# A change to a kernel

A Trainium2 kernel in Tile. Each change is traced through the code before it is run; then its result is given, and at the end why.

## The inputs

From the reference program:

~~~python
D_MODEL = 2048
BATCH = 1
SEQ = 1024
DEPTH = 1
PLE_DIM = 256
ATTN_WIDTH = D_MODEL // 2
POOL_WIDTH = D_MODEL - ATTN_WIDTH
HEAD_DIM = 64
N_HEADS = ATTN_WIDTH // HEAD_DIM
N_KV_HEADS = max(1, N_HEADS // 8)
KV_GROUP = N_HEADS // N_KV_HEADS
WINDOW = 128
BLOCK = WINDOW
POOL_WINDOWS = (2, 4, 8, 16)
N_POOL_GROUPS = len(POOL_WINDOWS)
POOL_GROUP_DIM = POOL_WIDTH // N_POOL_GROUPS
REL_BUCKETS = 32
REL_MAX_DIST = 128
LN_EPS = 1e-5
DEEPNORM_ALPHA = (2.0 * DEPTH) ** 0.25
DEEPNORM_BETA = (8.0 * DEPTH) ** -0.25
Q_COLS = N_HEADS * HEAD_DIM
KV_COLS = N_KV_HEADS * HEAD_DIM
SPLIT_SIZES = (Q_COLS, KV_COLS, KV_COLS, ATTN_WIDTH, POOL_WIDTH, POOL_WIDTH)
SPLIT_POINTS = tuple(int(c) for c in np.cumsum(SPLIT_SIZES)[:-1])
IN_COLS = int(sum(SPLIT_SIZES))
kernel_name = "hymba_swa_sink_pool_deepnorm"
_drawn_inputs = setup_inputs
def setup_inputs(seed: int = 0) -> dict:
    key = jax.random.key(seed)
    ks = jax.random.split(key, 14)
    f32 = jnp.float32
    x = jax.random.normal(ks[0], (BATCH, SEQ, D_MODEL), f32)
    p = jax.random.normal(ks[1], (DEPTH, BATCH, SEQ, PLE_DIM), f32)
    w_in = jax.random.normal(ks[2], (DEPTH, D_MODEL, IN_COLS), f32) * D_MODEL ** -0.5
    b_in = jax.random.normal(ks[3], (DEPTH, IN_COLS), f32) * 0.02
    w_out = jax.random.normal(ks[4], (DEPTH, D_MODEL, D_MODEL), f32) * (D_MODEL ** -0.5 * DEEPNORM_BETA)
    attn_sinks = jax.random.normal(ks[5], (DEPTH, N_HEADS), f32) * 0.5
    rel_bias = jax.random.normal(ks[6], (REL_BUCKETS, N_HEADS), f32) * 0.1
    w_pool = jax.random.normal(ks[7], (DEPTH, N_POOL_GROUPS, POOL_GROUP_DIM, POOL_GROUP_DIM), f32) * POOL_GROUP_DIM ** -0.5
    pool_scale = 1.0 + 0.1 * jax.random.normal(ks[8], (DEPTH, POOL_WIDTH), f32)
    w_ple = jax.random.normal(ks[9], (DEPTH, PLE_DIM, D_MODEL), f32) * PLE_DIM ** -0.5
    w_gate_ple = jax.random.normal(ks[10], (DEPTH, D_MODEL, D_MODEL), f32) * D_MODEL ** -0.5
    ln_gain = 1.0 + 0.02 * jax.random.normal(ks[11], (DEPTH, D_MODEL), f32)
    ln_bias = 0.02 * jax.random.normal(ks[12], (DEPTH, D_MODEL), f32)
    return {"x": x, "p": p, "w_in": w_in, "b_in": b_in, "w_out": w_out,
            "attn_sinks": attn_sinks, "rel_bias": rel_bias, "w_pool": w_pool,
            "pool_scale": pool_scale, "w_ple": w_ple, "w_gate_ple": w_gate_ple,
            "ln_gain": ln_gain, "ln_bias": ln_bias}
def setup_inputs(seed=0):
    import zlib
    import numpy as np
    out = dict(_drawn_inputs(seed))
    spreads = {}
    factors = {'b_in': 8.0,
     'attn_sinks': 61.315,
     'rel_bias': 26.333,
     'pool_scale': 3.58,
     'ln_gain': 8.44,
     'ln_bias': 8.442}
    for name, (base, spread) in spreads.items():
        noise = np.random.default_rng([zlib.crc32(name.encode()), seed]).standard_normal(out[name].shape)
        drawn = base * np.exp(spread * noise) if base else spread * noise
        out[name] = __import__('jax').numpy.asarray(drawn.astype(out[name].dtype))
    for name, factor in factors.items():
        out[name] = (out[name] * factor).astype(out[name].dtype)
    return out
~~~

## The kernel

This version passes the check below. Parts that the changes do not touch are left out, as marked.

~~~python
from contextlib import ExitStack
import numpy as np
import concourse.bass as bass
import concourse.tile as tile
from concourse import mybir
from concourse.masks import make_identity
F32 = mybir.dt.float32
F32R = mybir.dt.float32r
AF = mybir.ActivationFunctionType
ALU = mybir.AluOpType
PSUM = bass.MemoryType.PSUM
DRAM = bass.MemoryType.DRAM
P = 128
T = 512
H = 4 * P
D = 2048
NB = 16
ALPHA = 2.0 ** 0.25
EPS = 1e-5
NEG = -1e30
Q0, KB, VB, GA0, U0, GP0 = 0, 8, 9, 10, 18, 26
C_BIN, C_PS, C_G, C_B, C_SINK, C_HEAD, C_N = 0, 34, 42, 58, 74, 138, 202
UNITS = {"p1": "b11", "p2": "b21", "p6": "t2", "p5": "t1", "p7": "t3", "p3": "b22", "p4": "t4"}
ALONE = ("p1", "p2", "p6", "p5", "p7", "p3", "p4")
BESIDE = ("p1", "p2", "p5", "p6", "p7", "p3", "p4")
PLAIN = ("a11", "a12", "a21", "a22")
BANKS = ("qa", "qb"), ("qa", "qb"), ("sc", "sc")
F1, F2 = 768, 256
class Job:
    def __init__(self, w, b0, b1, half, first, done, tokens=2 * T, plain=False, ahead=None):
        self.ahead, self.filled = ahead, False
        self.w, self.b, self.half, self.first, self.done = w, (b0, b1), half, first, done
        self.tokens, self.plain = tokens, plain
class Layer:
    def __init__(self, ctx, tc, x, p, win, wgate, wout, wple, wpool, cst, rel, out):
        self.tc, self.nc = tc, tc.nc
        self.x, self.p, self.wple, self.wpool, self.rel, self.out = x, p, wple, wpool, rel, out
        self.win, self.wgate, self.wout = win, wgate, wout
        self.ctx = ctx
        self.dram = self.pool("dram", 1, space=DRAM)
        self.ps = self.pool("ps", 1, space=PSUM)
        self.fix = self.pool("fix", 1)
        self.sm = self.pool("sm", 3)
        self.wp = self.pool("w", 4)
        self.rp = self.pool("r", 5)
        self.sp = self.pool("s1", 2)
        self.clock = 0
        self.slot_n = T + 16
        self.todo = {}
        self.latest = {}
        self.n = 0
        self.cst = self.fix.tile([P, C_N], F32, name="cst")
        self.cst_src = cst
        self.groups, self.seq = [], []
        self.raw, self.unit, self.s1 = {}, {}, {}
        self.n_raw = self.n_split = self.n_used = 0
    def pool(self, n, b, ctx=None, **k):
        return (ctx or self.ctx).enter_context(self.tc.tile_pool(name=n, bufs=b, **k))
    def work_pool(self, n, b, ctx):
        return self.pool(n, b, ctx, side="right", reuse_waits="tile")
    def name(self, s):
        self.n += 1
        return f"{s}_{self.n}"
    def tile(self, pool, shape, tag, dt=F32, **k):
        return pool.tile(list(shape), dt, name=self.name(tag), tag=tag, **k)
    def slot(self, dt=F32):
        return self.tile(self.slots, [P, self.slot_n], "s", dt)
    def extra(self, dt=F32):
        return self.tile(self.extras, [P, T], "e", dt)
    def bank(self, tag, bufs, shape=(P, T)):
        return self.tile(self.ps, shape, tag, bufs=bufs)
    def scratch(self, s):
        n = self.name(s)
        return self.dram.tile([P, 2 * T], F32, name=n, tag=n)
    def c(self, i, n=1):
        return self.cst[:, i : i + n]
    def tt(self, out, a, b, op, eng=None):
        return (eng or self.nc.vector).tensor_tensor(out=out, in0=a, in1=b, op=op)
    def ident_act(self, out, a, bias=0.0, scale=1.0):
        self.nc.scalar.activation(out, a, AF.Identity, bias=bias, scale=scale)
    def lo(self, out, a, hi):
        self.tt(out, a, hi.bitcast(F32), ALU.subtract)
    def mark(self, engine, ins):
        self.latest[engine] = ins.ins
        return ins
    def load(self, out, src):
        self.nc.sync.dma_start(out=out, in_=src)
        return out
    def fetch(self, src, extra=False):
        s = self.extra() if extra else self.slot()
        return self.load(s[:, : src.shape[-1]], src)
    def split(self, src, extra=False):
        n = src.shape[-1]
        hi, lo = ((self.extra if extra else self.slot)(F32R)[:, :n] for _ in range(2))
        self.nc.scalar.copy(out=hi, in_=src)
        self.lo(lo, src, hi)
        return hi, lo
    def after(self, n, fn):
        self.todo.setdefault(self.clock + n, []).append(fn)
    def tick(self):
        self.clock += 1
        for fn in self.todo.pop(self.clock, []):
            fn()
    def later(self, n, fn):
        def run():
            with ExitStack() as ctx:
                for ins in self.latest.values():
                    ctx.enter_context(self.tc.issue_after(ins))
                fn()
        self.after(n, run)
    def drain(self):
        while self.todo:
            self.tick()
    def mm3(self, ps, w, x, start, stop):
        (wh, wl), (xh, xl) = w, x
        mm = self.nc.tensor.matmul
        mm(ps, wh, xh, start=start, stop=False, skip_group_check=True)
        mm(ps, wh, xl, start=False, stop=False, skip_group_check=True)
        mm(ps, wl, xh, start=False, stop=stop, skip_group_check=True)
    def add(self, *jobs):
        order = PLAIN if jobs[0].plain else ALONE if len(jobs) == 1 else BESIDE
        self.groups.append((jobs, order))
        self.seq += [(j, o) for o in order for j in jobs]
    def load_raw(self, job):
        if id(job) not in self.raw:
            self.raw[id(job)] = [self.tile(self.rp, [P, 2 * H], "raw") for _ in range(2)]
            for i in range(2):
                self.mark("SP", self.nc.sync.dma_start(out=self.raw[id(job)][i], in_=job.w[job.b[i], job.half]))
    def make_unit(self, i):
        job, o = self.seq[i]
        L, nc = self, self.nc
# ... lines 132 to 134 left out
        if o in ("p5", "p6") and id(job) not in self.s1:
            s1 = self.s1[id(job)] = self.tile(self.sp, [P, H], "s1")
            L.tt(s1, a21, a22, ALU.add)
            L.tt(a21, a11, a21, ALU.subtract)
            L.tt(a11, s1, a11, ALU.subtract)
            L.tt(a12, a12, a11, ALU.subtract)
        src = {"p1": a11, "p2": a12, "p5": self.s1.get(id(job)), "p6": a11, "p7": a21, "p3": a12, "p4": a22,
               "a11": a11, "a12": a12, "a21": a21, "a22": a22}[o]
        hi, lo = self.tile(self.wp, [P, H], "wh", F32R), self.tile(self.wp, [P, H], "wl", F32R)
        nc.scalar.copy(out=hi, in_=src)
        L.lo(lo, src, hi)
        self.unit[i] = (hi, lo)
        if o in ("p4", "a22"):
            self.raw[id(job)] = None
    def units_to(self, n):
        while self.n_split < min(n, len(self.seq)):
            self.make_unit(self.n_split)
            self.n_split += 1
    def take(self):
        i = self.n_used
        self.n_used += 1
        self.units_to(i + 4)
        return self.unit.pop(i)
    def split_unit(self, u, src):
        hi, lo = (self.tile(self.xp, [P, 4, self.F], f"{u}{s}", F32R) for s in "hl")
        n = 4 // len(src)
        for i, r in enumerate(src):
            h, l = ((t[:, n * i : n * i + n] if n > 1 else t[:, i]) for t in (hi, lo))
            self.nc.scalar.copy(out=h, in_=r)
            self.lo(l, r, h)
        self.x_set[u] = (hi, lo)
    def two(self):
        return self.tile(self.twos, [P, 2, self.F], "two")
    def set_from(self, get, F, keep=None, first=None):
        r = {}
        def fetch(u):
            h, k = int(u[2]) - 1, 2 * (int(u[1]) - 1)
            r[u] = [self.load(self.two(), get(h, k + i)) for i in range(2)]
        def sub(u, a, b, place):
            out = []
            for k in range(2):
                o = r[place][k] if place else self.two()
                self.tt(o, r[a][k], r[b][k], ALU.subtract)
                if keep:
                    self.load(keep[u][k], o)
                out.append(o)
            r[u] = out
        split = lambda u: self.split_unit(u, r[u])
        def begin():
            self.F = F
            if first:
                first(fetch)
                return
            for u in ("b11", "b21", "b12", "b22"):
                fetch(u)
        def s0():
            split("b11")
        def s1():
            split("b21")
            sub("t1", "b12", "b11", "b11")
        def s2():
            split("t1")
            sub("t2", "b22", "t1", None if keep else "t1")
        def s3():
            split("t2")
            sub("t3", "b22", "b12", "b12")
        def s4():
            split("t3")
            sub("t4", "b21", "t2", "b21")
        return [begin, s0, s1, s2, s3, s4, lambda: split("b22"), lambda: split("t4")]
    def set_kept(self, get, keep):
        r = {}
        def fetch(i):
            if i < 7:
                u = UNITS[BESIDE[i]]
                h, k = int(u[2:] or 1) - 1, 2 * (int(u[1]) - 1)
                r[u] = []
                for n in range(2):
                    src = keep[u][n] if u in keep else get(h, k + n)
                    r[u] += [self.fetch(src[:, m]) for m in range(2)]
        def step(i):
            u = UNITS[BESIDE[i]]
            self.split_unit(u, r.pop(u))
            fetch(i + 2)
        def begin():
            self.F = T
            fetch(0)
            fetch(1)
        return [begin] + [lambda i=i: step(i) for i in range(7)]
    def gather(self, dst, ps, first):
        if first:
            self.mark("ACT", self.nc.scalar.copy(out=dst, in_=ps))
        else:
            self.mark("DVE", self.tt(dst, dst, ps, ALU.add))
    def add_to(self, dst, ps, first):
        self.gather(dst, ps, False)
    def finished(self, job, i, t):
        if job.first is None or job.filled:
            job.done(job.b[i], t)
            return
        self.nc.gpsimd.dma_start(out=t, in_=job.first(job.b[i]), accum_op=ALU.add)
        if job.ahead:
            job.ahead(job.b[i])
        self.later(3, lambda: job.done(job.b[i], t))
    def run_group(self, g, steps=()):
        jobs, order = self.groups[g]
        ahead = [j for js, _ in self.groups[g + 1 : g + 2] for j in js]
        st = {}
        for i, job in enumerate(jobs):
            self.load_raw(job)
            st[job] = dict(tags=BANKS[i], out=[self.new_part(b) for b in job.b], filled=job.filled)
        for step in steps[:1]:
            step()
        for i, o in enumerate(order):
            for step in steps[i + 1 : i + 2]:
                step()
            for job in jobs:
                self.product(job, o, st[job])
                if i == (2 if len(jobs) + len(ahead) > 2 else 0) and job is jobs[-1]:
                    for j in ahead:
                        self.load_raw(j)
                self.tick()
    def product(self, job, o, s):
        c11, c12, c21, c22 = (t[:, h] for t in s["out"] for h in range(2))
        ta, tb = s["tags"]
        wh, wl = self.take()
        xh, xl = self.x_set[UNITS[o]]
        n = xh.shape[-1]
        if o in ("p1", "p2", "p5"):
            s[o] = self.bank(ta if o == "p1" else tb, 2)[:, :n]
        ps = s["p5" if o == "p3" else o if o in s else "p1"]
        for k in range(4):
            f = slice(k * P, (k + 1) * P)
            self.mm3(ps, (wh[:, f], wl[:, f]), (xh[:, k], xl[:, k]), k == 0 and o in s, k == 3)
        into = self.add_to if s["filled"] else self.gather
        if o in ("p1", "p2"):
            into(c11, ps, o == "p1")
        elif o == "p5":
            into(c22, ps, True)
        elif o == "p6":
            into(c12, ps, True)
        elif o == "p7":
            into(c22, ps, False)
        elif o == "p3":
            into(c12, ps, False)
        else:
            into(c21, ps, True)
            for i, t in enumerate(s["out"]):
                self.finished(job, i, t)
    def run_plain(self, g):
        (job,), order = self.groups[g]
        self.load_raw(job)
        for js, _ in self.groups[g + 1 : g + 2]:
            self.load_raw(js[0])
        for i in range(2):
            ps = self.bank(BANKS[0][i], 2)[:, :F2]
            for u in range(2):
                wh, wl = self.take()
                for k in range(4):
                    f = slice(k * P, (k + 1) * P)
                    self.mm3(ps, (wh[:, f], wl[:, f]), self.x_plain(4 * u + k), u + k == 0, u + k == 4)
                if u:
                    t = self.new_part(job.b[i])
                    self.add_to(t, ps, False)
                    job.done(job.b[i], t)
                self.tick()
    def k_build(self, g, src):
        nc = self.nc
        s, o = slice(64 * g, 64 * g + 64), slice(64 - 64 * g, 128 - 64 * g)
        for h in range(2):
            kf = src[h]
            self.ident_act(kf[s], kf[s], self.c(C_BIN + KB)[s])
            kh, kl = self.kk[h] = tuple(self.tile(self.kv, [P, T], f"k{i}{h}", F32R) for i in "hl")
            for d in (s, o):
                nc.scalar.copy(out=kh[d], in_=kf[s])
            for d in (s, o):
                self.lo(kl[d], kf[s], kh[s])
    def v_build(self, g, src):
        nc = self.nc
        def build(h):
            vf = src[h]
            ps = self.bank("tr", 1, (P, 4, 2, 64))
            for i in range(4):
                nc.tensor.transpose(ps[:, i].rearrange("p g d -> p (g d)"), vf[:, i * P : (i + 1) * P], self.ident)
            v = self.vv[h] = self.tile(self.kv, [P, 4, P], f"v{h}", F32R)
            nc.scalar.copy(out=v[:, :, 0:64], in_=ps[:, :, g])
            self.lo(v[:, :, 64:128], ps[:, :, g], v[:, :, 0:64])
        for h in range(2):
            self.ident_act(src[h], src[h], self.c(C_BIN + VB))
            self.after(2 + h, lambda h=h: build(h))
    def queries(self, j, c):
        self.ident_act(c, c, self.b8[:, j : j + 1], 0.125)
        self.load(self.qd[j], c.rearrange("p h t -> p (h t)"))
    def heads(self, h, j):
        nc, g = self.nc, j // 4
        st = self.tile(self.sm, [P, 64], "st")
        mx, neg, sk, den, rec = (st[:, 8 * i : 8 * i + 8] for i in range(5))
        qs, sc, pt, pv, pre, bias = [], {}, {}, {}, [], []
        def begin():
            rq = self.fetch(self.qd[j][:, h * T : h * T + T])
            bias.append(self.slot()[:, :T].rearrange("p (e k) -> p e k", e=2))
            self.load(bias[0], self.rel[j])
            qs.extend([self.slot(F32R), self.slot(F32R)])
            a, b = slice(0, 64), slice(64, 128)
            nc.scalar.copy(out=qs[0][a, :T], in_=rq[a, :T])
            self.lo(qs[0][b, :T], rq[a, :T], qs[0][a, :T])
            nc.scalar.copy(out=qs[1][b, :T], in_=rq[b, :T])
            self.lo(qs[1][a, :T], rq[b, :T], qs[1][b, :T])
        def k0(bq):
            return P if h == 0 and bq == 0 else 0
# ... lines 345 to 361 left out
        def shift(bq):
            f = slice(2 * bq, 2 * bq + 4)
            nc.vector.tensor_scalar(out=neg[:, f], in0=mx[:, f], scalar1=-1.0, scalar2=None, op0=ALU.mult)
            self.tt(sk[:, f], self.c(C_SINK + 8 * j + 2 * bq, 4), neg[:, f], ALU.add)
            nc.scalar.activation(sk[:, f], sk[:, f], AF.Exp)
# ... lines 367 to 429 left out
    def gate_ahead(self, j):
        self.got["ga", j] = [self.fetch(self.pre[j][:, h * T : h * T + T]) for h in range(2)]
    def gate_attn(self, j, c):
        nc = self.nc
        nc.scalar.activation(c, c, AF.Silu, bias=self.c(C_BIN + GA0 + j))
        for h, pre in enumerate(self.got.pop(("ga", j))):
            f = slice(h * T, h * T + T)
            self.tt(pre, pre, c[:, h], ALU.mult)
            self.load(self.cc[j // 2][:, j % 2, f], pre)
    def gate_pool(self, j, c):
        nc = self.nc
        nc.scalar.activation(c, c, AF.Silu, bias=self.c(C_BIN + GP0 + j))
        self.load(self.sgp[j], c.rearrange("p h t -> p (h t)"))
# ... lines 443 to 473 left out
    def mix(self, g):
        nc = self.nc
        wh, wl = (t.rearrange("p (k d) -> p k d", k=2) for t in self.got.pop(("wp", g)))
        gates = self.got.pop(("sg", g))
        for h in range(2):
            for e in range(2):
# ... lines 480 to 486 left out
                self.load(self.cc[4 + j // 2][:, j % 2, h * T : h * T + T], sg)
    def embed_in(self, r=None):
        if not r:
            r = [self.fetch(self.p[h][:, k]) for h in range(2) for k in range(2)]
            self.later(2, lambda: self.embed_in(r))
            return
        self.pp = {}
# ... lines 494 to 500 left out
    def embed_w(self, i):
        def make(r):
            self.we[i] = [t.rearrange("p (b k m) -> p b k m", b=2, k=2) for t in self.split(r)]
        if i < 8:
            r = self.fetch(self.wple[i // 2][:, (i % 2) * T : (i % 2) * T + T])
            self.later(2, lambda: make(r))
    def embed(self, j, c):
# ... lines 508 to 510 left out
        def rest(h):
            ps = self.bank("sc", 2)
            for k in range(2):
                self.mm3(ps, tuple(t[:, j % 2, k] for t in self.we[j // 2]), self.pp[h, k], k == 0, k == 1)
            xx = x[h]
            self.tt(c[:, h], c[:, h], ps, ALU.mult)
            nc.vector.scalar_tensor_tensor(out=c[:, h], in0=xx, scalar=ALPHA, in1=c[:, h], op0=ALU.mult, op1=ALU.add)
            if h:
                self.load(self.r[j], c.rearrange("p h t -> p (h t)"))
        for h in range(2):
            self.later(1 + 2 * (j % 2) + h, lambda h=h: rest(h))
        if j % 2:
            self.after(1, lambda: self.embed_w(j // 2 + 1))
    def embed_ahead(self, j):
        self.got["x", j] = [self.fetch(self.xb(h, j)) for h in range(2)]
    def xb(self, h, k):
        return self.x[h, k // 2][:, k % 2]
    def centre_weights(self, at, by):
        nc = self.nc
        cells = [(b, h) for b in range(NB) for h in range(2)]
        sums = self.fix.tile([P, 8, NB], F32, name="wsum")
        mean = self.fix.tile([P, 8], F32, name="wmean")
        now = []
        def fetch(b, h):
            now.append(self.load(self.tile(self.cw, [P, H], "cw"), self.wout[b, 0][:, h * H : h * H + H]))
        def add_up(b, h):
            k = now.pop().rearrange("p (k m) -> p k m", k=4)
            nc.vector.reduce_sum(sums[:, 4 * h : 4 * h + 4, b : b + 1], k, axis=mybir.AxisListType.X)
        def take_mean():
            nc.vector.reduce_sum(mean.rearrange("p (k b) -> p k b", b=1), sums, axis=mybir.AxisListType.X)
            nc.vector.tensor_scalar(out=mean, in0=mean, scalar1=1.0 / D, scalar2=None, op0=ALU.mult)
        def centre(b, h):
            w = now.pop()
            k = w.rearrange("p (k m) -> p k m", k=4)
            m = mean[:, 4 * h : 4 * h + 4].rearrange("p (k m) -> p k m", m=1).broadcast_to([P, 4, P])
            self.tt(k, k, m, ALU.subtract)
            self.load(self.wc[b, 0][:, h * H : h * H + H], w)
        for step in (add_up, centre):
            for c in cells:
                self.after(at, lambda c=c: fetch(*c))
                self.later(at + 2, lambda c=c, step=step: step(*c))
                at += by if step is centre else 2
            if step is add_up:
                self.later(at + 1, take_mean)
                at += 2
    def norm_begin(self, n, at, new):
        return dict(n=n, at=at, new=new, d={}, parts=[], cut=[(i, min(i + T, n)) for i in range(0, n, T)])
    def norm_square(self, L, j, d, wait=1):
        L["d"][j] = d
        last = len(L["d"]) == NB
        q = L["new"]("sq" if not L["parts"] else "q")
        self.nc.scalar.activation(q, d, AF.Square)
        if last or not L["parts"]:
            L["parts"].append(q)
        else:
            self.later(wait, lambda: self.tt(L["parts"][0], L["parts"][0], q, ALU.add))
    def norm_spread(self, L, out, w, src, scale=1.0):
        for i, e in L["cut"]:
            ps = self.bank("sc", 2)[:, : e - i]
            self.nc.tensor.matmul(ps, w, src[:, i:e], start=True, stop=True)
            self.nc.scalar.activation(out[:, i:e], ps, AF.Copy, scale=scale)
    def norm_scale(self, L):
        nc, n = self.nc, L["n"] // P
        ps = self.bank("pv", 1, (P, 16))
        st = self.tile(self.sm, [P, 64], "st")
        var, rstd = st[:, :n], st[:, 32 : 32 + n]
        for b in range(n):
            for i, a in enumerate(L["parts"]):
                nc.tensor.matmul(ps[:, b : b + 1], a[:, b * P : (b + 1) * P], self.ones[:, 0:1], start=i == 0,
                                 stop=i == len(L["parts"]) - 1, skip_group_check=True)
        nc.vector.tensor_scalar(out=var, in0=ps[:, :n], scalar1=1.0 / D, scalar2=EPS, op0=ALU.mult, op1=ALU.add)
        self.tt(rstd, var, self.mhalf[:, :n], ALU.pow, nc.gpsimd)
        dg = L["new"]("dg")
        for b in range(n):
            f = slice(b * P, b * P + P)
            nc.scalar.activation(dg[:, f], self.ident, AF.Copy, scale=rstd[:, b : b + 1])
        L["a"] = L["new"]("a")
        self.norm_spread(L, L["a"], self.ones, dg)
    def norm_out(self, L, j):
        d = L["d"].pop(j)
        self.tt(d, d, L["a"], ALU.mult)
        self.ident_act(d, d, self.c(C_B + j), self.c(C_G + j))
        for i, e in L["cut"]:
            h, f = divmod(L["at"] + i, T)
            self.load(self.out[h, j][:, f : f + e - i], d[:, i:e])
    def run(self):
        nc, tc, fix = self.nc, self.tc, self.fix
        self.cw = self.pool("cw", 1)
        warm = self.tile(self.cw, [P, H], "cw", F32R)[:, :256]
        nc.vector.memset(warm.bitcast(F32), 0.0)
        wps = self.bank("tr", 1)[:, :256]
        for i in range(14):
            nc.tensor.matmul(wps, warm[:, :P], warm, start=True, stop=True)
        hid = [self.scratch("h") for _ in range(34)]
        gat = [self.scratch("g") for _ in range(NB)]
# ... lines 606 to 608 left out
        self.r = [self.scratch("r") for _ in range(NB)]
        kvd = {b: self.scratch("kv") for b in (KB, VB)}
        co = [self.scratch("co") for _ in range(NB)]
        nm = self.scratch("nm")
        self.wc = {(b, 0): self.scratch("wc") for b in range(NB)}
        self.cc = [self.dram.tile([P, 2, 2 * T], F32, name=f"cc{i}", tag=f"cc{i}") for i in range(8)]
        kept = {u: [self.dram.tile([P, 2, T], F32, name=f"{u}{k}", tag=f"{u}{k}") for k in range(2)] for u in ("t1", "t2", "t3", "t4")}
        self.got = {}
        self.diff, self.we, self.kk, self.vv, self.x_set = {}, {}, {}, {}, {}
        win, wgate, wout = self.win, self.wgate, self.wout
        pairs = lambda b, n: [(b + 2 * i, b + 2 * i + 1) for i in range(n)]
        flat = lambda c: c.rearrange("p h t -> p (h t)")
        halves = lambda t: t.rearrange("p (h t) -> p h t", h=2)
        store = lambda w: hid if w is win else gat
        qkv = [(win, *p) for p in [(KB, VB)] + pairs(Q0, 4)]
        ga, gp, u = ([(win, *p) for p in pairs(b, 4)] for b in (GA0, GP0, U0))
        rest = gp + u + ga[:1] + [(wgate, *p) for p in pairs(0, 8)] + ga[1:]
        def keep(where):
            return lambda b, c: self.load(where[b], flat(c))
        def kept_part(where):
            return lambda b: halves(where[b])
        def finish(b, c):
            if b in (KB, VB):
                self.load(kvd[b], flat(c))
            else:
                self.queries(b - Q0, c)
        def consume(w):
            def done(b, c):
                if w is wgate:
                    self.embed(b, c)
                elif b >= GP0:
                    self.gate_pool(b - GP0, c)
                elif b >= U0:
                    self.pool_u(b - U0, c)
                else:
                    self.gate_attn(b - GA0, c)
            return done
        def jobs(todo, half, first, done, tokens=2 * T, ahead=None):
            return [Job(w, b0, b1, half, first(w), done(w), tokens, ahead=ahead) for w, b0, b1 in todo]
        s1 = jobs(qkv, 0, lambda w: None, lambda w: keep(hid))
        s2 = jobs(qkv, 1, lambda w: kept_part(hid), lambda w: finish)
        s2 += jobs(rest, 1, lambda w: None, lambda w: keep(store(w)))
        s3 = jobs(rest, 0, lambda w: kept_part(store(w)), consume)
        for j in s3:
            j.ahead = self.embed_ahead if j.w is wgate else (lambda b: self.gate_ahead(b - GA0)) if j.b[0] < U0 else None
        mixed = [(wout, *p) for p in pairs(0, 8)]
        centred = [(self.wc, *p) for p in pairs(0, 8)]
        s4 = jobs(mixed, 1, lambda w: kept_part(self.r), lambda w: lambda b, c: self.co_done(b, c))
        s5 = jobs(centred, 0, lambda w: lambda b: co[b][:, :F1].rearrange("p (h t) -> p h t", h=2), lambda w: lambda b, c: self.first_done(b, c), F1)
        for j in s5[-2:]:
            j.filled = True
        s6 = [Job(w, b0, b1, 0, None, lambda b, c: self.second_done(b, c), F2, plain=True) for w, b0, b1 in centred]
        self.add(*s1[:3])
        self.add(*s1[3:])
        for s in (s2, s3, s4, s5):
            self.add(*s[:2])
            for j in s[2:-2]:
                self.add(j)
            self.add(*s[-2:])
        for j in s6:
            self.add(j)
        n2, n3, n4, n5 = (len(s) - 2 for s in (s2, s3, s4, s5))
        most = ExitStack()
        self.xp = self.pool("x", 1, most, reuse_waits="tile")
        parts, work, over = ExitStack(), ExitStack(), ExitStack()
        pp = self.work_pool("p", 5, parts)
        p1 = self.work_pool("p1", 1, work)
        six = 5 * [pp] + [p1]
        def part_of_six(b):
            six.append(six.pop(0))
            return self.tile(six[-1], [P, 2, T], "part")
        self.new_part = part_of_six
        r1 = self.work_pool("r1", 1, work)
        self.twos = self.work_pool("twos", 9, work)
        xs = [lambda h, k, k0=k0: self.x[h, k0 + k] for k0 in (0, 4)]
        for job in s1[:3]:
            self.raw[id(job)] = [self.tile(self.rp if job is not s1[2] or i else r1, [P, 2 * H], "raw") for i in range(2)]
        def piece(job, t, f):
            self.load(self.raw[id(job)][t][:, f], job.w[job.b[t], job.half][:, f])
        lo, up, all_ = slice(0, H), slice(H, 2 * H), slice(0, 2 * H)
        def first(fetch):
            piece(s1[0], 0, lo)
            fetch("b11")
            piece(s1[1], 0, lo)
            piece(s1[2], 0, lo)
            piece(s1[0], 0, up)
            fetch("b21")
            piece(s1[1], 0, up)
            piece(s1[2], 0, up)
            fetch("b12")
            for job in s1[:3]:
                piece(job, 1, all_)
            fetch("b22")
            self.load(self.cst, self.cst_src)
            self.units_to(4)
        begin, *steps = self.set_from(xs[0], T, kept, first)
        begin()
        self.run_group(0, steps)
        self.ident = fix.tile([P, P], F32, name="ident")
        make_identity(nc, self.ident)
        self.ones = fix.tile([P, P], F32, name="ones")
        nc.gpsimd.memset(self.ones, 1.0)
        self.mhalf = fix.tile([P, 8], F32, name="mhalf")
        nc.gpsimd.memset(self.mhalf, -0.5)
        self.b8 = fix.tile([P, 8], F32, name="b8")
        nc.gpsimd.tensor_scalar(out=self.b8, in0=self.c(C_BIN, 8), scalar1=0.125, scalar2=1.0, op0=ALU.mult, op1=ALU.mult)
        begin, *steps = self.set_from(xs[1], T)
        begin()
        self.run_group(1)
        g = 2
        self.run_group(g, steps)
        work.close()
        work = ExitStack()
        self.new_part = lambda b: self.tile(pp, [P, 2, T], "part")
        self.slots = self.work_pool("slots", 16, work)
        self.kv = self.work_pool("kv", 1, over)
        def build_kv(b, build, group):
            src = [self.fetch(kvd[b][:, h * T : h * T + T]) for h in range(2)]
            self.later(2, lambda: build(group, src))
        t = 8
        self.after(4, lambda: build_kv(KB, self.k_build, 0))
        self.after(5, lambda: build_kv(VB, self.v_build, 0))
        for i in range(16):
            self.after(t + 9 * i, lambda i=i: self.heads(i % 2, i // 2))
        self.after(t + 63 + 8, lambda: build_kv(KB, self.k_build, 1))
        self.after(t + 63 + 22, lambda: build_kv(VB, self.v_build, 1))
        self.centre_weights(2, 3)
        begin, *steps = self.set_kept(xs[0], kept)
        for i in range(1, n2):
            if i == n2 - 1:
                begin()
# ... lines 740 to 742 left out
        for i in range(n3):
            if i == 3:
                over.close()
                over = ExitStack()
                self.extras = self.work_pool("e2", 6, over)
            if self.groups[g + i + 1][0][0].b[0] == 0 and i < n3 - 1:
                self.after(6, self.embed_in)
                self.after(7, lambda: self.embed_w(0))
            if i == n3 - 1:
                over.close()
                work.close()
                work = ExitStack()
                self.slots = self.work_pool("slots1", 4, work)
                self.twos = self.work_pool("twos1", 9, work)
                pooled()
            self.run_group(g + i, () if i else steps)
        g += n3
        half = F1 // 2
        attended, *make_attended = self.set_from(lambda h, k: self.cc[k][:, :, h * half : h * half + half], half)
        csum = []
        def co_done(b, c):
            self.load(co[b], flat(c))
            if b == 0:
                csum.append(self.tile(d0, [P, 2 * T], "csum", bufs=1))
                nc.scalar.copy(out=csum[0], in_=flat(c))
            else:
                self.tt(csum[0], csum[0], flat(c), ALU.add)
        self.co_done = co_done
        for i in range(n4):
            if i == 1:
                work.close()
                work = ExitStack()
                self.twos = self.work_pool("twos2", 8, work)
                d0 = self.work_pool("d0", 5, work)
            if i == n4 - 1:
                attended()
            self.run_group(g + i, () if i else make_pooled)
        g += n4
        most.close()
        tail = ExitStack()
        pool = lambda n, b: self.pool(n, b, tail, reuse_waits="tile")
        self.xp, lns, d2 = pool("x1", 1), pool("ln", 1), pool("d2", 6)
        filled = {}
        def new_d(b):
            if b in filled:
                return filled[b]
            if b < 5:
                return self.tile(d0, [P, 2, half], "d")
            if b >= 10:
                return self.tile(d2, [P, 2, half], "d")
            return self.tile(pp, [P, 2 * T], "part")[:, :F1].rearrange("p (h t) -> p h t", h=2)
        def take_mean():
            self.norm_spread(dict(cut=[(0, T), (T, 2 * T)]), csum[0], self.ones, csum[0], -1.0 / D)
            self.load(nm, csum[0])
        def less_mean(t, f):
            nc.gpsimd.dma_start(out=t, in_=nm[:, f], accum_op=ALU.add)
        for b in range(12, 16):
            filled[b] = self.tile(d2, [P, 2, half], "d")
        self.later(4, lambda: [self.load(flat(filled[b]), co[b][:, :F1]) for b in filled])
        self.later(5, take_mean)
        self.after(8, lambda: [less_mean(flat(filled[b]), slice(0, F1)) for b in filled])
        self.new_part = new_d
        one = self.norm_begin(F1, 0, lambda kind: self.tile(lns, [P, F1], "q" if kind == "dg" else kind, bufs=2 if kind in ("q", "dg") else 1))
        def first_done(b, c):
            if b in filled:
                self.norm_square(one, b, flat(c))
                return
            less_mean(flat(c), slice(0, F1))
            self.later(4, lambda: self.norm_square(one, b, flat(c)))
        self.first_done = first_done
        for i in range(n5):
            self.run_group(g + i, () if i else make_attended)
        g += n5
        hi, lo = ([self.tile(self.xp, [P, 4, half], f"{u}{s}", F32R).rearrange("p k t -> p (k t)") for u in ("b11", "b21")] for s in "hl")
        for k in range(4):
            r = self.load(self.two()[:, :, :F2], self.cc[k][:, :, F1:])
            f = slice((k % 2) * 2 * F2, (k % 2) * 2 * F2 + 2 * F2)
            h, l = (t[k // 2][:, f].rearrange("p (k t) -> p k t", k=2) for t in (hi, lo))
            nc.scalar.copy(out=h, in_=r)
            self.lo(l, r, h)
        self.x_plain = lambda k: tuple(t[k // 4][:, (k % 4) * F2 : (k % 4) * F2 + F2] for t in (hi, lo))
        cells = []
        def cell():
            if not cells:
                t = self.tile(self.xp, [P, 4, half], ("t1h", "t1l", "t2h", "t2l")[cell.n]).rearrange("p k t -> p (k t)")
                cells.extend(t[:, i * F2 : i * F2 + F2] for i in range(6))
                cell.n += 1
            return cells.pop(0)
        cell.n = 0
        d256 = [cell() for _ in range(NB)]
        for b, t in enumerate(d256):
            self.load(t, co[b][:, F1:])
        for b, t in enumerate(d256):
            less_mean(t, slice(F1, 2 * T))
        self.new_part = lambda b: d256[b]
        qs = [cell() for _ in range(4)]
        def new(kind):
            if kind == "q":
                qs.append(qs.pop(0))
                return qs[-1]
            return cell()
        two = self.norm_begin(F2, F1, new)
        self.second_done = lambda b, c: self.norm_square(two, b, c)
        self.later(4, lambda: self.norm_scale(one))
        for j in range(NB):
            self.later(5 + (2 * j) // 3, lambda j=j: self.norm_out(one, j))
        for i in range(8):
            self.run_plain(g + i)
        self.drain()
        self.norm_scale(two)
        for j in range(NB):
            self.norm_out(two, j)
        tail.close()
        work.close()
        parts.close()
def _bucket(d):
    large = 16 + (np.log(np.float32(max(d, 1)) / np.float32(16)) / np.float32(np.log(8.0)) * np.float32(16)).astype(np.int32)
    return d if d < 16 else min(int(large), 31)
def _blocks(w):
    return np.ascontiguousarray(w.reshape(2, 8, P, -1, P).transpose(3, 0, 2, 1, 4)).reshape(-1, 2, P, 1024)
def _layout(x, p, w_in, b_in, w_out, attn_sinks, rel_bias, w_pool, pool_scale, w_ple, w_gate_ple, ln_gain, ln_bias):
# ... lines 864 to 870 left out
    a["wpool"] = w_pool[0].reshape(2, 2, 2, P, 256).transpose(0, 3, 1, 2, 4).reshape(2, P, 1024)
    head = np.ones((4, 16), np.float32)
    for g in range(4):
        w = 2 << g
# ... lines 875 to 884 left out
def build(nc, tc, a, out):
    with ExitStack() as ctx:
        Layer(ctx, tc, a["x"], a["p"], a["win"], a["wgate"], a["wout"], a["wple"], a["wpool"], a["cst"], a["rel"], out).run()
def kernel(**inputs):
    import concourse.bacc as _bacc
    from concourse.bass_utils import run_bass_kernel_spmd as _run
    arrays = _layout(**{k: np.asarray(v) for k, v in inputs.items()})
    nc = _bacc.Bacc("TRN2", target_bir_lowering=False, num_devices=1, dynamic_dma_scratch_size=1024)
    a = {k: nc.dram_tensor(f"in_{k}", v.shape, F32, kind="ExternalInput").ap() for k, v in arrays.items()}
    out = nc.dram_tensor("out_0", (2, NB, P, T), F32, kind="ExternalOutput").ap()
    with tile.TileContext(nc) as tc:
        build(nc, tc, a, out)
    r = _run(nc, [{f"in_{k}": v for k, v in arrays.items()}], core_ids=[0])
    o = r.results[0]["out_0"]
    return np.ascontiguousarray(o.transpose(0, 3, 1, 2)).reshape(1, 1024, D)
~~~

## The check

Each version is built for the chip and then run in the instruction-level simulator with its race detector on. The run must end, and the outputs must be finite and agree with the reference within bounds. A version can fail by a data race, a semaphore race, a deadlock, NaN or inf, wrong values, a read of memory that it has not written, or a refusal by the build. The simulator fills memory that was never written with NaN and refuses most reads of bytes that still belong to an earlier tile. Tile gives a tile its slot at its first write; tiles of one tag take their slots in the order in which the code first writes them, while other ready work may be reordered; a deadlock over slots is found when the kernel is built. The race detector takes semaphore waits and drains, with what follows from them, as order. Queue order serves between TensorE's matmuls and transposes, except in the row-tile case below; on another engine it does not order a compute instruction's write after an earlier compute instruction's read, whatever the distance. It also counts as data races, when nothing orders them, two engines on one PSUM bank and 32-partition quadrant, reads included; two matmuls from different row tiles of one tiling mode into one bank and quadrant; and two Pool instructions in which different Q7 cores both read or both write the same 16 partitions, the cores being counted from each operand's start partition. A wait on an engine's compute instruction covers its earlier compute instructions. Most reads of SBUF or PSUM bytes last written under another tensor's name are refused, padding included.

## Change 1, to the kernel above

~~~diff
--- before.py
+++ after.py
@@ -28,7 +28,7 @@
 F1, F2 = 768, 256
 class Job:
     def __init__(self, w, b0, b1, half, first, done, tokens=2 * T, plain=False, ahead=None):
-        self.ahead, self.filled = ahead, False
+        self.ahead, self.filled, self.mean, self.wait = ahead, False, False, 4
         self.w, self.b, self.half, self.first, self.done = w, (b0, b1), half, first, done
         self.tokens, self.plain = tokens, plain
 class Layer:
@@ -116,7 +116,7 @@
         mm = self.nc.tensor.matmul
         mm(ps, wh, xh, start=start, stop=False, skip_group_check=True)
         mm(ps, wh, xl, start=False, stop=False, skip_group_check=True)
-        mm(ps, wl, xh, start=False, stop=stop, skip_group_check=True)
+        return mm(ps, wl, xh, start=False, stop=stop, skip_group_check=True)
     def add(self, *jobs):
         order = PLAIN if jobs[0].plain else ALONE if len(jobs) == 1 else BESIDE
         self.groups.append((jobs, order))
@@ -235,7 +235,7 @@
         self.nc.gpsimd.dma_start(out=t, in_=job.first(job.b[i]), accum_op=ALU.add)
         if job.ahead:
             job.ahead(job.b[i])
-        self.later(3, lambda: job.done(job.b[i], t))
+        self.later(job.wait, lambda: job.done(job.b[i], t))
     def run_group(self, g, steps=()):
         jobs, order = self.groups[g]
         ahead = [j for js, _ in self.groups[g + 1 : g + 2] for j in js]
@@ -250,7 +250,7 @@
                 step()
             for job in jobs:
                 self.product(job, o, st[job])
-                if i == (2 if len(jobs) + len(ahead) > 2 else 0) and job is jobs[-1]:
+                if i == (0 if g else 2) and job is jobs[-1]:
                     for j in ahead:
                         self.load_raw(j)
                 self.tick()
@@ -263,9 +263,13 @@
         if o in ("p1", "p2", "p5"):
             s[o] = self.bank(ta if o == "p1" else tb, 2)[:, :n]
         ps = s["p5" if o == "p3" else o if o in s else "p1"]
+        mean = job.mean and {"p1": slice(0, n), "p5": slice(n, 2 * n)}.get(o)
         for k in range(4):
             f = slice(k * P, (k + 1) * P)
-            self.mm3(ps, (wh[:, f], wl[:, f]), (xh[:, k], xl[:, k]), k == 0 and o in s, k == 3)
+            mm = self.mm3(ps, (wh[:, f], wl[:, f]), (xh[:, k], xl[:, k]), k == 0 and o in s, k == 3 and not mean)
+        if mean:
+            mm = self.less_mean(ps, mean)
+        self.mark("PE", mm)
         into = self.add_to if s["filled"] else self.gather
         if o in ("p1", "p2"):
             into(c11, ps, o == "p1")
@@ -292,7 +296,10 @@
                 wh, wl = self.take()
                 for k in range(4):
                     f = slice(k * P, (k + 1) * P)
-                    self.mm3(ps, (wh[:, f], wl[:, f]), self.x_plain(4 * u + k), u + k == 0, u + k == 4)
+                    mm = self.mm3(ps, (wh[:, f], wl[:, f]), self.x_plain(4 * u + k), u + k == 0, False)
+                if u:
+                    mm = self.less_mean(ps, slice(F1, 2 * T))
+                self.mark("PE", mm)
                 if u:
                     t = self.new_part(job.b[i])
                     self.add_to(t, ps, False)
@@ -553,6 +560,23 @@
             if step is add_up:
                 self.later(at + 1, take_mean)
                 at += 2
+    def mean_to_subtract(self, total, nm, w, cut):
+        nc = self.nc
+        nc.gpsimd.memset(w.bitcast(F32), 1.0 / 64)
+        self.norm_spread(dict(cut=cut), total, self.ones, total, -1.0 / D)
+        nc.gpsimd.dma_start(out=nm, in_=total)
+        h = F1 // 2
+        self.tt(total[:, h:F1], total[:, h:F1], total[:, :h], ALU.subtract)
+        z = total.bitcast(F32R)
+        for i, e in cut:
+            hi = self.one["new"]("hi")[:, : e - i]
+            a, b = slice(0, 64), slice(64, P)
+            nc.scalar.copy(out=hi[b], in_=total[b, i:e])
+            nc.scalar.copy(out=z[a, i:e], in_=total[a, i:e])
+            self.tt(z[b, i:e], total[b, i:e], hi[b].bitcast(F32), ALU.subtract)
+        self.z, self.w64 = z, w
+    def less_mean(self, ps, f):
+        return self.nc.tensor.matmul(ps, self.w64, self.z[:, f], start=False, stop=True, skip_group_check=True)
     def norm_begin(self, n, at, new):
         return dict(n=n, at=at, new=new, d={}, parts=[], cut=[(i, min(i + T, n)) for i in range(0, n, T)])
     def norm_square(self, L, j, d, wait=1):
@@ -584,7 +608,7 @@
         for b in range(n):
             f = slice(b * P, b * P + P)
             nc.scalar.activation(dg[:, f], self.ident, AF.Copy, scale=rstd[:, b : b + 1])
-        L["a"] = L["new"]("a")
+        L["a"] = L["parts"][0]
         self.norm_spread(L, L["a"], self.ones, dg)
     def norm_out(self, L, j):
         d = L["d"].pop(j)
@@ -652,9 +676,11 @@
         for j in s3:
             j.ahead = self.embed_ahead if j.w is wgate else (lambda b: self.gate_ahead(b - GA0)) if j.b[0] < U0 else None
         mixed = [(wout, *p) for p in pairs(0, 8)]
-        centred = [(self.wc, *p) for p in pairs(0, 8)]
+        centred = [(self.wc, *p) for p in pairs(4, 6) + pairs(0, 2)]
         s4 = jobs(mixed, 1, lambda w: kept_part(self.r), lambda w: lambda b, c: self.co_done(b, c))
         s5 = jobs(centred, 0, lambda w: lambda b: co[b][:, :F1].rearrange("p (h t) -> p h t", h=2), lambda w: lambda b, c: self.first_done(b, c), F1)
+        for j in s5[2:]:
+            j.mean = True
         for j in s5[-2:]:
             j.filled = True
         s6 = [Job(w, b0, b1, 0, None, lambda b, c: self.second_done(b, c), F2, plain=True) for w, b0, b1 in centred]
@@ -725,9 +751,9 @@
         def build_kv(b, build, group):
             src = [self.fetch(kvd[b][:, h * T : h * T + T]) for h in range(2)]
             self.later(2, lambda: build(group, src))
-        t = 8
-        self.after(4, lambda: build_kv(KB, self.k_build, 0))
-        self.after(5, lambda: build_kv(VB, self.v_build, 0))
+        t = 9
+        self.after(5, lambda: build_kv(KB, self.k_build, 0))
+        self.after(6, lambda: build_kv(VB, self.v_build, 0))
         for i in range(16):
             self.after(t + 9 * i, lambda i=i: self.heads(i % 2, i // 2))
         self.after(t + 63 + 8, lambda: build_kv(KB, self.k_build, 1))
@@ -760,6 +786,14 @@
         half = F1 // 2
         attended, *make_attended = self.set_from(lambda h, k: self.cc[k][:, :, h * half : h * half + half], half)
         csum = []
+        p6 = []
+        def part_of(b):
+            pool = pp
+            if p6:
+                p6.append(p6.pop(0))
+                pool = p6[-1]
+            return self.tile(pool, [P, 2, T], "part")
+        self.new_part = part_of
         def co_done(b, c):
             self.load(co[b], flat(c))
             if b == 0:
@@ -773,7 +807,8 @@
                 work.close()
                 work = ExitStack()
                 self.twos = self.work_pool("twos2", 8, work)
-                d0 = self.work_pool("d0", 5, work)
+                p6.extend(5 * [pp] + [self.work_pool("p6", 1, work)])
+                d0 = self.work_pool("d0", 4, work)
             if i == n4 - 1:
                 attended()
             self.run_group(g + i, () if i else make_pooled)
@@ -782,33 +817,29 @@
         tail = ExitStack()
         pool = lambda n, b: self.pool(n, b, tail, reuse_waits="tile")
         self.xp, lns, d2 = pool("x1", 1), pool("ln", 1), pool("d2", 6)
-        filled = {}
+        filled, turn = {}, []
         def new_d(b):
             if b in filled:
                 return filled[b]
-            if b < 5:
-                return self.tile(d0, [P, 2, half], "d")
-            if b >= 10:
-                return self.tile(d2, [P, 2, half], "d")
-            return self.tile(pp, [P, 2 * T], "part")[:, :F1].rearrange("p (h t) -> p h t", h=2)
-        def take_mean():
-            self.norm_spread(dict(cut=[(0, T), (T, 2 * T)]), csum[0], self.ones, csum[0], -1.0 / D)
-            self.load(nm, csum[0])
-        def less_mean(t, f):
-            nc.gpsimd.dma_start(out=t, in_=nm[:, f], accum_op=ALU.add)
-        for b in range(12, 16):
+            i = len(turn)
+            turn.append(b)
+            if i < 4 or i >= 10:
+                return self.tile(d0 if i < 4 else d2, [P, 2, half], "d")
+            return flat(part_of(b))[:, :F1].rearrange("p (h t) -> p h t", h=2)
+        for b in range(4):
             filled[b] = self.tile(d2, [P, 2, half], "d")
         self.later(4, lambda: [self.load(flat(filled[b]), co[b][:, :F1]) for b in filled])
-        self.later(5, take_mean)
-        self.after(8, lambda: [less_mean(flat(filled[b]), slice(0, F1)) for b in filled])
+        w64 = self.tile(d0, [P, P], "w64", F32R, bufs=1)
+        self.later(6, lambda: self.mean_to_subtract(csum[0], nm, w64, [(0, T), (T, 2 * T)]))
         self.new_part = new_d
-        one = self.norm_begin(F1, 0, lambda kind: self.tile(lns, [P, F1], "q" if kind == "dg" else kind, bufs=2 if kind in ("q", "dg") else 1))
+        one = self.one = self.norm_begin(F1, 0, lambda kind: self.tile(lns, [P, F1], "sq" if kind == "sq" else "q", F32R if kind == "hi" else F32,
+                                                                       bufs=1 if kind == "sq" else 2))
         def first_done(b, c):
-            if b in filled:
+            if 4 <= b < 8:
+                nc.gpsimd.dma_start(out=flat(c), in_=nm[:, :F1], accum_op=ALU.add)
+                self.later(4, lambda: self.norm_square(one, b, flat(c)))
+            else:
                 self.norm_square(one, b, flat(c))
-                return
-            less_mean(flat(c), slice(0, F1))
-            self.later(4, lambda: self.norm_square(one, b, flat(c)))
         self.first_done = first_done
         for i in range(n5):
             self.run_group(g + i, () if i else make_attended)
@@ -832,8 +863,6 @@
         d256 = [cell() for _ in range(NB)]
         for b, t in enumerate(d256):
             self.load(t, co[b][:, F1:])
-        for b, t in enumerate(d256):
-            less_mean(t, slice(F1, 2 * T))
         self.new_part = lambda b: d256[b]
         qs = [cell() for _ in range(4)]
         def new(kind):
~~~

### Trace

1. The diff, hunk by hunk.
   - `Job` gains `mean=False` and `wait=4`.
   - `mm3` returns its last matmul.
   - `finished` replaces `later(3, ...)` by `later(job.wait, ...)`.
   - `run_group` calls `load_raw` for the next group at i=0, except in group 0.
   - `product` adds a mean matmul on p1 and p5, and marks "PE". `run_plain` adds one with `slice(F1, 2 * T)`.
   - `mean_to_subtract` and `less_mean` are new, with names `z` and `w64`.
   - `norm_scale` reuses `L["parts"][0]` for `a`.
   - `centred` is reordered to blocks 4..15, then 0..3, and `mean` is set on `s5[2:]`.
   - `t` goes from 8 to 9, and the two `build_kv` calls move by one tick.
   - `part_of` and the pool `p6` appear, and `d0` drops from 5 to 4 buffers.
   - The tail takes new `new_d`, `filled`, `w64` and `first_done`; the accumulating DMAs into `d256` go.

2. Mean arithmetic. In `product`, p1's bank also carries p6, p7 and p4, and p5's bank carries p5 and p3. c11 = p1 + p2 and c21 come from p1's bank alone; c12 and c22 take both banks. With the mean m0 of columns 0..383 added to p1, and m1 - m0 added to p5, c11 and c21 receive m0 while c12 and c22 receive m1. The line `self.tt(total[:, h:F1], total[:, h:F1], total[:, :h], ALU.subtract)` with h=384 makes m1 - m0, and the slices are (0,384) and (384,768). The sum is right. The plain tail reads columns 768..1023, which stay untouched.

3. The stationary operand. `w64` holds 1/64. Rows 0..63 of `z` hold the rounded mean, rows 64..127 the remainder, so the contraction gives hi + lo. `z` is written in full under F32R in both cuts, and is a bitcast of the same `csum` tile. Both `tt` inputs start at partition 64. Engine and memory are legal: the matmul reads SBUF and writes one PSUM bank.

4. Space while s4 runs with `twos2`, in bytes.
   - raw 20480, w 16384, s1 4096, sm 768, cw 2048, x 14 × 8192 = 114688.
   - pp 20480, and twos2 8 × 3072 = 24576, taking its F=384.
   - p6 4096, and d0 4 × 3072 + 4096 + 512 = 16896.
   - These make 224512. The visible `fix` tiles add about 2.4 KiB, giving nearly 227000.
   - The active partition is 229376 and the kernel asks for a scratch of 1024, so about 1.3 KiB remains. No refusal is established here.

5. The default `wait` moves from 3 to 4, and no line in the diff sets `wait` otherwise. Which boundaries feel it? Only jobs with `first` set and not `filled`: the qkv jobs of s2, then s3, s4 and s5. The rest of s2 has `first` None and calls `done` at once, so s2 into s3 is unaffected.

6. Two jobs followed by one (s3 group 0 into 1). Let job 0's p4 product run at clock C. Ticks follow: C+1 after it, C+2 after job 1's p4, C+3 after p1, C+4 after p2. Four parts are held, and the single job's first part takes the fifth slot at p1. Its second part is first written at p5, after C+4, where the old parts' readers have been issued. That closes.

7. One job followed by two (s3 into its last group). Two old parts, then two new first parts at p1, make four of five slots. The old job's `done` runs at C+4, after the first p2. p2 writes into c11, which already has a slot. That closes too.

8. Two jobs followed by two: the last group of s3 and the first of s4. `self.add(*s[-2:])` and `self.add(*s[:2])` give each group two jobs in order `BESIDE`. Call the old parts A, B (job 0) and C, D (job 1), all from `pp`, which has `bufs` 5. In s4's first group `p6` is still an empty list, since it is extended at `i == 1`; `part_of` therefore uses `pp`.
   - Clock C: job 0's p4 calls `finished`, which schedules `done` for A and B at C+4. Tick to C+1.
   - Job 1's p4 schedules C and D at C+5. Tick to C+2.
   - s4 job 0, p1: `gather(c11, ps, True)` first writes E, which takes the fifth slot. Tick to C+3.
   - s4 job 1, p1: `gather(c11, ps, True)` first writes F. Five slots are held by A, B, C, D and E, so F's ACT copy must wait for a release. Tick to C+4.
   - Only now do `done(A)` and `done(B)` run.
   With the old value 3, they ran on the tick after s4 job 0's p1, before F's copy.

9. Can the scheduler lift A's readers ahead of F's copy, being other ready work? The last jobs of s3 are `ga` pairs, so `done` is `gate_attn`, whose first instruction is `nc.scalar.activation(c, c, AF.Silu, ...)` on ACT. It runs inside `later`, which enters `issue_after(ins)` for every entry of `self.latest`. `gather` has just executed `self.mark("ACT", self.nc.scalar.copy(out=dst, in_=ps))` for F, so `latest["ACT"]` is F's copy. The Silu on A therefore has an edge behind F's copy. F's copy waits for one of A, B, C, D or E. A and B need their Silu; C and D are read one tick later still, under the same kind of edge; E is freed only after its own later products and `done`. No slot can come free: a cycle. It involves only ACT order and slots, so it holds on every schedule.

10. Could a tick fall between the groups and rescue it? `make_pooled` runs steps only, no ticks in the printed setters; `pooled()` precedes s3's last group. An extra tick between the two groups would be needed, and `run_group` ticks only after products. None is printed.

11. Remaining places, briefly. In s4 into s5 the first four parts come from `d0`, four fresh slots, so no such cycle arises. The PE marks only add order behind matmuls already issued. `norm_scale` reuses `parts[0]`: its matmuls read it before `norm_spread` overwrites it, and Tile tracks that. The `_layout` and `heads` lines are partly left out and are not judged.

12. Weighing. The mean arithmetic holds and the space appears to fit, but the extra tick in `finished` makes s4's second first-part ask for a sixth `pp` slot while the readers that would free one are queued behind that very write. This is certain and found when the kernel is built, ahead of any numeric question. The forecast is a deadlock over slots.

Verdict before the run: it deadlocks (chance of passing: 4 in 100).

### Result

The version deadlocked.

~~~text
DeadlockException: Deadlock detected!
Tile part_2120_10778 (needed by I-10834, InstTensorCopy from kernel.py::226) is waiting for a slot of tag 'part' of pool 'p' (bufs=5); all of that tag's slots are held by part_2066_10480, part_2067_10481, part_2068_10482, part_2069_10483, part_2118_10776.
Tile s_2114_10767 (needed by I-10768, InstDMACopy from kernel.py::87) is waiting for a slot of tag 's' of pool 'slots1' (bufs=4); all of that tag's slots are held by s_2108_10740, s_2109_10742, s_2110_10745, s_2111_10747.
Tile qb_2151_10938 (needed by I-10939, InstMatmult from kernel.py::117) is waiting for a slot of tag 'qb' of pool 'ps' (bufs=2); all of that tag's slots are held by qb_2143_10894, qb_2148_10920.
Tile wh_2160_11000 (needed by I-11002, InstTensorCopy from kernel.py::144) is waiting for a slot of tag 'wh' of pool 'w' (bufs=4); all of that tag's slots are held by wh_2138_10862, wh_2146_10916, wh_2154_10960, wh_2156_10977.
Tile raw_2180_11148 (needed by I-11150, InstDMACopy from kernel.py::128) is waiting for a slot of tag 'raw' of pool 'r' (bufs=5); all of that tag's slots are held by raw_2078_10526, raw_2079_10529, raw_2080_10530, raw_2133_10835, raw_2134_10836.
If the tiles on a line above must be live at the same time, raise bufs= for their tag or give some of them another tag.
  line 924, in kernel: with tile.TileContext(nc) as tc:
~~~

## Trying a fix

Steps 8 and 9 found this fault. `part_2120` is F, asked for by the copy in `gather`; the five slots of `p` are held by `part_2066` to `part_2069` (A to D) and `part_2118` (E). Only the last pair of s3 needs its `done` one tick earlier, through the `wait` field.

~~~diff
--- before.py
+++ after.py
@@ -676,4 +676,6 @@
         for j in s3:
             j.ahead = self.embed_ahead if j.w is wgate else (lambda b: self.gate_ahead(b - GA0)) if j.b[0] < U0 else None
+        for j in s3[-2:]:
+            j.wait = 3
         mixed = [(wout, *p) for p in pairs(0, 8)]
         centred = [(self.wc, *p) for p in pairs(4, 6) + pairs(0, 2)]
~~~

`gate_attn` on A and B is now traced before F's copy, so its edges end at E's copy and A or B can free F's slot. C and D follow on the next tick, behind the raw load of `raw_2134`, which already holds a slot in the message. No byte is added. The risk lies in the unseen tail: at clock 6 the mean asks for an `sc` bank. Chance of passing: 80 in 100.

The patched version was refused by the build.

~~~text
DOES NOT COMPILE: [INTERNAL_ERROR] [NCC_INLA001] Unhandled exception with message: === BIR verification failed ===
Reason: Instruction output is consumed by FP32r matmult I-12362 but is not rounded to FP32r
Instruction: I-11172
Opcode: TensorCopy
Instruction Source: (TensorCopy: I-11172)Source Kernel "kernel:"File "kernel.py",line 803
Output index: 0
Argument AP:
Access Pattern: [[1024,128],[1,1024]]
Offset: 0
Memory Location: {csum_2185_11171}@SB<0,163296>(128x4096)#Internal DebugInfo: <csum_2185_11171||[128, 1024]>
[cut]
~~~

### A second try, on top of the first

The build gets past scheduling, so the deadlock over `part` is gone and a fault that it hid shows. The message names `csum_2185`, 128 by 1024, written by a TensorCopy and consumed by an FP32r matmul without rounding. That is `nc.scalar.copy(out=csum[0], ...)` in `co_done`: `z = total.bitcast(F32R)` makes this F32 tile the moving operand of `less_mean`. Its sums, the spread and the difference are F32 writes too, and bitcasting those would lose the sums' precision. One repair is a tile of its own whose every writer is F32R. Another 4096 bytes would not fit beside step 4's total. Once the spread has gone into the still unused `q` and `sq` tiles, `csum` is dead, and its slot can serve.

~~~diff
--- before.py
+++ after.py
@@ -561,18 +561,19 @@
                 self.later(at + 1, take_mean)
                 at += 2
-    def mean_to_subtract(self, total, nm, w, cut):
+    def mean_to_subtract(self, total, nm, w, z):
         nc = self.nc
         nc.gpsimd.memset(w.bitcast(F32), 1.0 / 64)
-        self.norm_spread(dict(cut=cut), total, self.ones, total, -1.0 / D)
-        nc.gpsimd.dma_start(out=nm, in_=total)
+        m, rest = self.one["new"]("q"), self.one["new"]("sq")
+        self.norm_spread(dict(cut=[(0, T), (T, F1)]), m, self.ones, total, -1.0 / D)
+        self.norm_spread(dict(cut=[(0, F2)]), rest, self.ones, total[:, F1:], -1.0 / D)
+        nc.gpsimd.dma_start(out=nm[:, :F1], in_=m)
         h = F1 // 2
-        self.tt(total[:, h:F1], total[:, h:F1], total[:, :h], ALU.subtract)
-        z = total.bitcast(F32R)
-        for i, e in cut:
+        self.tt(m[:, h:F1], m[:, h:F1], m[:, :h], ALU.subtract)
+        for src, i, e in ((m, 0, F1), (rest, F1, 2 * T)):
             hi = self.one["new"]("hi")[:, : e - i]
             a, b = slice(0, 64), slice(64, P)
-            nc.scalar.copy(out=hi[b], in_=total[b, i:e])
-            nc.scalar.copy(out=z[a, i:e], in_=total[a, i:e])
-            self.tt(z[b, i:e], total[b, i:e], hi[b].bitcast(F32), ALU.subtract)
+            nc.scalar.copy(out=hi[b], in_=src[b, : e - i])
+            nc.scalar.copy(out=z[a, i:e], in_=src[a, : e - i])
+            self.tt(z[b, i:e], src[b, : e - i], hi[b].bitcast(F32), ALU.subtract)
         self.z, self.w64 = z, w
     def less_mean(self, ps, f):
@@ -833,5 +834,5 @@
         self.later(4, lambda: [self.load(flat(filled[b]), co[b][:, :F1]) for b in filled])
         w64 = self.tile(d0, [P, P], "w64", F32R, bufs=1)
-        self.later(6, lambda: self.mean_to_subtract(csum[0], nm, w64, [(0, T), (T, 2 * T)]))
+        self.later(6, lambda: self.mean_to_subtract(csum[0], nm, w64, self.tile(d0, [P, 2 * T], "csum", F32R, bufs=1)))
         self.new_part = new_d
         one = self.one = self.norm_begin(F1, 0, lambda kind: self.tile(lns, [P, F1], "sq" if kind == "sq" else "q", F32R if kind == "hi" else F32,
~~~

Every writer of `z` now has an F32R output, and 768 plus 256 columns cover it. `csum` is last read by the three spread matmuls, before `z` is first written, so one slot suffices and no byte is added. `m` takes one `q` slot, `hi` the other; `sq` is free before the first `norm_square`. Only `nm[:, :F1]` is read later. Risks are a third `sc` bank in group 0 and the F32 view in the `w64` memset, which `warm` also uses. Chance of passing: 80 in 100.

The patched version passed the check.

The run confirms both patches together: the scheduler finds slots and the build accepts `z`; the patched version was not run on a chip. They cure the faults. The last pair of s3 gives up the longer wait, and columns 768 to 1023 of the mean no longer reach `nm`, where nothing reads them. The `w64` memset through an F32 view passes as it stands. The first forecast did not foresee the refusal over rounding.

## Why change 1 failed

The deciding rule is the code's: work queued behind a slot request cannot be what frees the slot. Before the change, the fixed 3 in `finished` put job 0's `done` ahead of the second first-part's request.

The second rule is the build's, from its message: a computed value that an FP32r matmul consumes must be written with an F32R output, and the build looks at the earlier writes to the same tile too. Rewriting `csum` under an F32R bitcast afterwards does not clear its first F32 copy. The old kernel met this rule because the mean reached the parts by accumulating DMA and `csum` fed only plain F32 matmuls.

On a chip. The build stops while the instructions are being ordered, so no program exists and nothing reaches a chip.

The trace in hindsight. The forecast of the deadlock was right, and steps 8 and 9 decided it.

Step 3 accepted `z` because it "is written in full under F32R in both cuts". It did not weigh the F32 writes to the same `csum` tile, which the build refused once the deadlock was gone.

Step 2 says c11 and c21 come "from p1's bank alone"; c11 also adds p2's own bank, which carries no mean. It also says that columns 768..1023 "stay untouched"; the subtraction skips them, but the cut (512, 1024) rewrites them through `z[a, i:e]` and `z[b, i:e]`. Neither reaches the verdict.

Step 10 rested partly on left-out lines: the definition of `make_pooled` is not printed. The result settles its doubt, since no extra tick came to the rescue. The space doubt of step 4 is settled by the patched version, which adds no tile beyond those slots and builds.

To carry over. When a change delays the callback that reads and frees old tiles, recount the slots at each boundary between groups, two jobs into two first, and check whether `issue_after` puts that reader behind a write that itself waits for the slot. When a change bitcasts a tile to F32R for a matmul, check its earlier writers too.
